# A change to a kernel

A Trainium2 kernel in raw Bass. Each change is traced through the code before it is run; then its result is given, and at the end why.

## The inputs

From the reference program:

~~~python
D_MODEL = 1024
BATCH = 1
SEQ = 512
DEPTH = 1
DEC_BATCH = 1
DEC_SEQ = 64
PAST_LEN = 512
CHUNK = 64
N_META = 16
EPS = 1e-6
ATT_HEADS = 8
ATT_KV_HEADS = 4
ATT_HEAD_DIM = 64
ATT_GROUP = ATT_HEADS // ATT_KV_HEADS
ATT_WIDTH = ATT_HEADS * ATT_HEAD_DIM
ATT_KV_WIDTH = ATT_KV_HEADS * ATT_HEAD_DIM
Q_BLOCK = 128
FORGET_BIAS_INIT = 3.0
HG_HEADS = 4
HG_KEY_DIM = 128
HG_VAL_DIM = 128
HG_KEY_WIDTH = HG_HEADS * HG_KEY_DIM
HG_VAL_WIDTH = HG_HEADS * HG_VAL_DIM
MIX_WIDTH = ATT_WIDTH + HG_VAL_WIDTH
IN_SPLITS = (ATT_WIDTH, ATT_KV_WIDTH, ATT_KV_WIDTH, ATT_HEADS,
             HG_KEY_WIDTH, HG_KEY_WIDTH, HG_VAL_WIDTH, HG_VAL_WIDTH)
IN_OFFSETS = tuple(int(o) for o in np.cumsum((0,) + IN_SPLITS))
IN_WIDTH = IN_OFFSETS[-1]
PEER_HEADS = 8
PEER_N_KEYS = 128
PEER_N_EXPERTS = PEER_N_KEYS * PEER_N_KEYS
PEER_TOPK = 16
PEER_HALF = 128
PEER_QUERY_DIM = 2 * PEER_HALF
PEER_TOKEN_BLOCK = 256
kernel_name = "fox_hgrn2_peer_streaming_step"
def setup_inputs(seed: int = 0) -> dict:
    key = jax.random.key(seed)
    ks = jax.random.split(key, 19)
    f32 = jnp.float32
    def nrm(k, shape, scale):
        return jax.random.normal(k, shape, f32) * scale
    return {
        "x_prompt": nrm(ks[0], (BATCH, SEQ, D_MODEL), 1.0),
        "x_sample": nrm(ks[1], (DEC_BATCH, DEC_SEQ, D_MODEL), 1.0),
        "cache_k": nrm(ks[2], (DEPTH, DEC_BATCH, PAST_LEN, ATT_KV_HEADS, ATT_HEAD_DIM), 1.0),
        "cache_v": nrm(ks[3], (DEPTH, DEC_BATCH, PAST_LEN, ATT_KV_HEADS, ATT_HEAD_DIM), 1.0),
        "cache_logf": jax.nn.log_sigmoid(FORGET_BIAS_INIT + nrm(ks[4], (DEPTH, DEC_BATCH, PAST_LEN, ATT_HEADS), 1.0)),
        "state_hgrn": nrm(ks[5], (DEPTH, DEC_BATCH, HG_HEADS, HG_KEY_DIM, HG_VAL_DIM), 0.5),
        "meta_tokens": nrm(ks[6], (N_META, D_MODEL), 1.0),
        "w_in": nrm(ks[7], (DEPTH, D_MODEL, IN_WIDTH), D_MODEL ** -0.5),
        "b_forget": FORGET_BIAS_INIT + nrm(ks[8], (DEPTH, ATT_HEADS), 0.1),
        "hg_lb_logits": nrm(ks[9], (DEPTH + 1, HG_KEY_WIDTH), 0.5),
        "hg_norm_gain": 1.0 + nrm(ks[10], (DEPTH, HG_VAL_WIDTH), 0.02),
        "w_out": nrm(ks[11], (DEPTH, MIX_WIDTH, D_MODEL), MIX_WIDTH ** -0.5),
        "norm1_gain": 1.0 + nrm(ks[12], (DEPTH, D_MODEL), 0.02),
        "norm2_gain": 1.0 + nrm(ks[13], (DEPTH, D_MODEL), 0.02),
        "peer_w_query": nrm(ks[14], (DEPTH, D_MODEL, PEER_HEADS * PEER_QUERY_DIM), D_MODEL ** -0.5),
        "peer_sub_keys": nrm(ks[15], (DEPTH, PEER_HEADS, 2, PEER_N_KEYS, PEER_HALF), PEER_HALF ** -0.5),
        "peer_expert_u": nrm(ks[16], (DEPTH, PEER_N_EXPERTS, D_MODEL), D_MODEL ** -0.5),
        "peer_expert_v": nrm(ks[17], (DEPTH, PEER_N_EXPERTS, D_MODEL), PEER_HEADS ** -0.5),
        "final_norm_gain": 1.0 + nrm(ks[18], (D_MODEL,), 0.02),
    }
def setup_inputs(seed=0):
    import zlib
    import numpy as np
    out = dict(_drawn_inputs(seed))
    spreads = {}
    factors = {'cache_logf': 10.075, 'hg_norm_gain': 3.152, 'final_norm_gain': 8.407, 'norm2_gain': 3.485}
    for name, (base, spread) in spreads.items():
        noise = np.random.default_rng([zlib.crc32(name.encode()), seed]).standard_normal(out[name].shape)
        drawn = base * np.exp(spread * noise) if base else spread * noise
        out[name] = __import__('jax').numpy.asarray(drawn.astype(out[name].dtype))
    for name, factor in factors.items():
        out[name] = (out[name] * factor).astype(out[name].dtype)
    return out
~~~

## The kernel

This version passes the check below. Parts that the changes do not touch are left out, as marked.

~~~python
from contextlib import ExitStack
import concourse.bass as bass
from concourse import mybir
F32 = mybir.dt.float32
I32 = mybir.dt.int32
U32 = mybir.dt.uint32
ALU = mybir.AluOpType
ACT = mybir.ActivationFunctionType
AX_X = mybir.AxisListType.X
P = 128
D = 1024
DC = D // P
EPS = 1e-6
N_META = 16
N_SAMPLE = 64
SEQ = 512
PAST = 512
TILES = 1 + SEQ // P
HEADS = 8
KV_HEADS = 4
KV_W = 256
HD = 64
HG = 4
HK = 128
HW = HG * HK
IN_W = 3080
FG0 = 1024
GROUP_COLS = [0, 512, 1032, 1544, 2056, 2568]
G_Q, G_KV, G_HQ, G_HF, G_HI, G_HGATE = range(6)
FIRST_ORDER = [G_HQ, G_HF, G_HI, G_HGATE, G_Q, G_KV]
LATER_ORDER = [G_HQ, G_HF, G_HGATE, G_KV, G_Q, G_HI]
# ... lines 32 to 36 left out
SLOTS = PH * TOPK
GROUP = 16
S_GROUPS = SLOTS // 2 // GROUP
T_GROUPS = SLOTS // GROUP
GROUPS = S_GROUPS + (TILES - 1) * T_GROUPS
RING = 17
RING_D = 8
STRIP, QUAD = 32, 4
TABLES = 3
PARTS = TILES - 2
WO_RING = 5
LEVELS = [64, 32, 16, 8, 4, 2, 1]
NL = len(LEVELS)
# ... lines 50 to 62 left out
META0 = 64
# ... lines 64 to 66 left out
C_ID, C_FOLD, C_TRI, C_TRIS, C_MASK, C_IOTA = 0, 128, 256, 384, 512, 640
C_LEV = C_IOTA + TOPK
def build(nc, x_prompt, x_sample, cache_kt, cache_v, cache_logf, state_hgrn, meta_tokens, w_in,
# ... lines 70 to 73 left out
    with ExitStack() as ctx:
        def sb(name, shape, dt=F32):
            return ctx.enter_context(nc.sbuf_tensor(name, shape, dt))
        def sem(name):
            return ctx.enter_context(nc.semaphore(name))
        PA, PB, PC, PD = [ctx.enter_context(nc.psum_tensor(n, [P, D], F32)) for n in ("PA", "PB", "PC", "PD")]
# ... lines 80 to 94 left out
        ident = consts[:, C_ID:C_ID + P]
# ... lines 96 to 101 left out
        h2 = sb("h2", [P, D])
        rows = sb("rows", [P, D])
        rows_t = sb("rows_t", [P, D])
        w1 = sb("w1", [P, 2048])
        w2 = sb("w2", [P, 2048])
# ... lines 107 to 120 left out
        lev = sb("lev", [P, TILES * D])
# ... lines 122 to 155 left out
        staged_act, staged_dve, stored, dve_step, act_step = (sem(n) for n in (
            "staged_act", "staged_dve", "stored", "dve_step", "act_step"))
# ... lines 158 to 161 left out
        sc_done, sc_max, p_done, pt_done, pt_evac, o_done, att_done = (sem(n) for n in (
# ... lines 163 to 165 left out
        gram_done, at_ready, ho_done, ho_evac, st_done, st_new, mix_ready = (sem(n) for n in (
            "gram_done", "at_ready", "ho_done", "ho_evac", "st_done", "st_new", "mix_ready"))
        mixt_done, mixt_evac, x1_ready, h2_ready, x1_saved, h2t_done, h2t_evac = (sem(n) for n in (
# ... lines 169 to 173 left out
        v_free, vdiag_done, y_part_ready, y_part_saved = (sem(n) for n in (
            "v_free", "vdiag_done", "y_part_ready", "y_part_saved"))
        b_in, u_free, gelu_done, wgt_done = (sem(n) for n in (
            "b_in", "u_free", "gelu_done", "wgt_done"))
        mask_hgain_in, masks_ready, h2_copied, h2_doubled, wo_used = (sem(n) for n in (
# ... lines 179 to 192 left out
        def problems(t):
# ... lines 194 to 196 left out
            return [(0, N_SAMPLE, k_sample, SAMPLE_KEYS, past + [(PAST, N_SAMPLE)]),
                    (META0, N_META, k_prompt, N_META, [(0, N_META)])]
        def value_rows(t, q0, block, n, g):
            cols = slice(HD * g, HD * (g + 1))
            if t or q0 == META0:
                return v_pr[0:n, block, cols]
            if block < PAST // P:
                return rows_t[:, KV_W * block + HD * g:KV_W * block + HD * (g + 1)]
            return act[0:n, SV + HD * g:SV + HD * (g + 1)]
        def sums_in_of(t):
            return 4 + (1 + t if t else 0)
        def heads_before(t):
            return HEADS * sum(len(problems(i)) for i in range(t))
# ... lines 210 to 216 stand in the diff
        for place, n in ITEM_PLACES:
            item_plan[place] = list(range(n_items, n_items + n))
            sigmoid_plan[place] = last_items
# ... lines 220 to 227 left out
        def w_group(n):
            first = GROUP_COLS[(FIRST_ORDER + LATER_ORDER)[n]]
# ... lines 230 to 232 left out
        def columns_of(t):
            first = (S_GROUPS + T_GROUPS * (t - 1)) * GROUP
            return range(first, first + SLOTS) if t else range(SLOTS // 2)
# ... lines 236 to 240 left out
        def blocks_of(t):
            for c in range(strips_of(t)):
                for q in range(P // STRIP):
                    row, col = (c * STRIP, q * STRIP) if t else (q // 2 * N_SAMPLE + c * STRIP, q % 2 * STRIP)
# ... lines 245 to 273 left out
        for t in range(1, TILES + 1):
            for place in [place for place, _ in DOT_PLACES + NEXT_PLACES] + ["end", "last", "rest"]:
                of_keys, of_values = dots_at.get((t, place), ()), values_at.get((t, place), ())
                quads = len(of_values) // QUAD
                for i in range(max(1, quads)):
                    for k in of_keys[len(of_keys) * i // max(1, quads):len(of_keys) * (i + 1) // max(1, quads)]:
                        u_place[k] = len(order)
                        order.append((t, k, None))
# ... lines 282 to 287 stand in the diff
            return ap.rearrange("p (a two m) -> p a two m", two=2, m=m)
        block = ctx.enter_context(nc.Block())
        @block.sync
        def _(sp):
            sp.dma_start(gain_1, norm1_gain[0].partition_broadcast(P)).then_inc(gain_in, 16)
            sp.wait_ge(x_clear, 1)
            sp.dma_start(xt[0:N_SAMPLE, :], x_sample[0]).then_inc(x_in, 16)
            sp.dma_start(xt[META0:META1, :], meta_tokens).then_inc(x_in, 16)
# ... lines 296 to 308 left out
            for par in range(2):
                sp.dma_start(k_sample[0:HD, par:HEADS:2, 0:PAST], cache_kt).then_inc(past_in, 16)
# ... lines 311 to 318 left out
            sp.dma_start(w1[:, 0:(NL + 1) * P], constants[:, C_LEV:C_LEV + (NL + 1) * P]).then_inc(mask_hgain_in, 16)
# ... lines 320 to 324 left out
            sp.dma_start(v_pr[0:N_META, 0, :], act[META0:META1, SV:SV + KV_W]).then_inc(past_in, 16)
            sp.wait_ge(staged_dve, 4)
            for of_sample, of_prompt, at, n in ((new_k_sample, new_k_prompt, SK, KV_W),
                                                (new_v_sample, new_v_prompt, SV, KV_W),
                                                (new_logf_sample, new_logf_prompt, SLF, HEADS)):
                sp.dma_start(of_sample, act[0:N_SAMPLE, at:at + n]).then_inc(first_stored, 16)
                sp.dma_start(of_prompt[0:N_META], act[META0:META1, at:at + n]).then_inc(first_stored, 16)
# ... lines 332 to 337 left out
            for row, n0, first, n in ((k_sample[96:97], 0, 0, SAMPLE_KEYS), (q_sums, 0, PAST, N_SAMPLE),
                                      (k_prompt[96:97], 0, SAMPLE_KEYS, N_META), (q_sums, META0, SAMPLE_KEYS, N_META)):
                sp.dma_start(row[:, :, n0:n0 + n], sums_dram[:, first:first + n].unsqueeze(0)).then_inc(sums_in, 16)
# ... lines 341 to 343 left out
            sp.dma_start(k_prompt[96:97, :, N_META:PROMPT_KEYS], sums_dram[:, meta:meta + SEQ].unsqueeze(0)).then_inc(sums_in, 16)
            for t in range(TILES):
                if t:
                    sp.wait_ge(sc_done, heads_before(t))
                    first = meta + P * (t - 1)
                    sp.dma_start(q_sums, sums_dram[:, first:first + P].unsqueeze(0)).then_inc(sums_in, 16)
# ... lines 350 to 354 left out
                sp.wait_ge(at_ready, HG * (t + 1))
                if t:
                    sp.dma_start(xm, x_prompt[0, (t - 1) * P:t * P, :]).then_inc(x2_in, 16)
                else:
                    sp.dma_start(xm[0:N_SAMPLE, :], x_sample[0]).then_inc(x2_in, 16)
                    sp.dma_start(xm[META0:META1, :], meta_tokens).then_inc(x2_in, 16)
                def load_w_out(c):
                    slot, src = c % WO_RING, w_out[0] if c < DC else peer_w_query[0, :, D:2 * D]
                    sp.dma_start(w_out_sb[:, slot, :], src[c % DC * P:(c % DC + 1) * P, :]).then_inc(wo_in[slot], 16)
                sp.wait_ge(ho_done, HG * (t + 1))
# ... lines 365 to 375 left out
                if t == 0:
                    sp.wait_ge(st_new, 1)
                    sp.dma_start(new_state_sample.rearrange("h k v -> k h v"),
                                 state[:, 1, :].rearrange("p (h v) -> p h v", h=HG)).then_inc(state_saved, 16)
                if t > 1:
                    sp.wait_ge(y_part_ready, t - 1)
# ... lines 382 to 393 stand in the diff
            sp.wait_ge(h2_copied, TILES)
            sp.dma_start(rows[:, :], final_norm_gain.partition_broadcast(P)).then_inc(gain_in, 16)
# ... lines 396 to 399 left out
            sp.wait_ge(y_part_saved, 16 * PARTS)
            sp.wait_ge(sc_done, heads_before(TILES))
            sp.dma_start(y_part, y_dram.rearrange("t p n -> p t n")).then_inc(y_part_in, 16)
            for t in range(TILES):
# ... lines 404 to 406 left out
                else:
                    sp.dma_start(y_sample[0], x1_all[0:N_SAMPLE, 0:D]).then_inc(y_saved, 16)
# ... lines 409 to 411 left out
        def _(pool):
# ... lines 413 to 422 left out
            for buf, first, end, value in ((qa, 64, P, 0.0), (lev, 64, P, 0.0), (k_pr, 64, P, 0.0), (qa, 96, 97, -1.0),
                                           (lev, 64, 65, 1.0), (k_pr, 64, 65, 1.0), (state[:, 0, :], 0, P, 0.0)):
                pool.memset(buf[first:end, :], value).then_inc(cleared, 1)
# ... lines 426 to 428 left out
            def link(ins):
                steps[0] += 1
                ins.then_inc(pool_step, 1)
                pool.wait_ge(pool_step, steps[0])
            def store(at, src, n=512):
                pool.dma_start(staged.rearrange("t p n -> p t n")[:, :, at:at + n], src).then_inc(stored, 16)
            def to_prompt(out, src):
                pool.dma_start(out[N_META:N_META + SEQ].rearrange("(t p) n -> p t n", p=P), src).then_inc(stored, 16)
# ... lines 437 to 449 left out
            for g, group in enumerate(LATER_ORDER):
# ... lines 451 to 457 left out
                if group == G_HQ:
                    pool.tensor_tensor(buf_a, buf_a, buf_b, ALU.mult).then_inc(later_done, 1)
                    pool.wait_ge(later_done, 1)
                    pool.dma_start(staged.rearrange("t p n -> p t n")[:, :, SHQ:SHQ + 512], buf_a).then_inc(hq_stored, 16)
                elif group == G_HF:
# ... lines 463 to 465 left out
                    pool.tensor_scalar(buf_d, buf_c, -1.0, 1.0, ALU.mult, ALU.add).then_inc(later_hf, 1)
                    pool.wait_ge(later_hf, 1)
                    store(SHK, buf_d)
                elif group == G_HGATE:
                    pool.tensor_tensor(buf_e, buf_e, buf_f, ALU.mult).then_inc(later_done, 1)
# ... lines 471 to 491 left out
            def slot_free(i):
# ... lines 493 to 495 left out
                if k is not None:
                    pool.wait_ge(u_free, k + 1)
# ... lines 498 to 510 left out
        def _(eng):
            steps = [0]
            def link(ins):
                steps[0] += 1
                ins.then_inc(act_step, 1)
                eng.wait_ge(act_step, steps[0])
# ... lines 517 to 524 left out
            eng.activation(h2[:, :], PA[:, :], ACT.Copy).then_inc(ht_evac, 1)
# ... lines 526 to 531 left out
            def later_evac_of(t):
                eng.wait_ge(later_turned, t + 1)
                eng.activation(xt_all[:, t, :], PA[:, :], ACT.Copy).then_inc(later_evac, 1)
            eng.wait_ge(proj_done, 1)
            eng.activation(w2[:, 0:512], PC[:, 0:512], ACT.Exp, scale=-1.0).then_inc(e_done, 1)
            eng.wait_ge(proj_done, 2)
            eng.activation(w2[:, 512:1024], PC[:, 512:1024], ACT.Exp, scale=-1.0).then_inc(e_done, 1)
            eng.wait_ge(proj_done, 3)
            eng.activation(act[:, SHI:SHI + 512], PD[:, 0:512], ACT.Copy).then_inc(staged_act, 1)
            later_evac_of(0)
            eng.wait_ge(proj_done, 4)
            eng.activation(w2[:, 1024:1536], PD[:, 512:1024], ACT.Exp, scale=-1.0).then_inc(e_done, 1)
            eng.wait_ge(f_ready, 1)
            eng.activation(act[:, SHL:SHL + 512], w2[:, 512:1024], ACT.Ln).then_inc(staged_act, 1)
            later_evac_of(1)
            eng.wait_ge(proj_done, 5)
            eng.activation(act[:, SQ:SQ + 512], PB[:, 0:512], ACT.Copy).then_inc(staged_act, 1)
            later_evac_of(2)
            eng.wait_ge(proj_done, 6)
            eng.activation(act[:, SK:SK + 512], PB[:, 512:1024], ACT.Copy).then_inc(staged_act, 1)
            later_evac_of(3)
            def item_evacs(t, place):
                if t:
                    return
                for n in item_plan[place]:
                    eng.wait_ge(item_done, n + 1)
                    psum = PD[:, 512 * (n % 2):512 * (n % 2) + 512]
                    if n == 0:
                        eng.activation(later_u, psum[:, 0:LATER * HEADS].rearrange("p (t n) -> p t n", n=HEADS),
                                       ACT.Copy).then_inc(item_evac, 1)
# ... lines 562 to 584 left out
            def strip_weights(t):
                eng.wait_ge(wgt_done, t + 1)
                first = columns_of(t)[0]
# ... lines 588 to 605 left out
            def gelu(t):
                cols = columns_of(t)
                eng.wait_ge(u_free, cols[-1] + 1)
                eng.activation(dots_all[:, cols[0]:cols[-1] + 1], dots_all[:, cols[0]:cols[-1] + 1],
                               ACT.Gelu).then_inc(gelu_done, 1)
            for t in range(TILES):
# ... lines 612 to 614 left out
                eng.activation(qa[0:HD, :], PA[0:HD, :], ACT.Copy, scale=SCALE).then_inc(q_ready, 1)
# ... lines 616 to 619 left out
                def exponentials(a, q, h):
                    _, m, _, n, _ = q
                    eng.wait_ge(sc_max, a + 1)
                    if a >= 2:
# ... lines 624 to 643 stand in the diff
                        eng.wait_ge(att_done, 1)
                    for h in range(HEADS):
                        exponentials(a + h, q, h)
                        if h:
                            turned(a + h - 1, q)
                        if n_q == 0:
                            diagonals(t, f"head{h}")
                        item_evacs(t, ("head", "meta")[n_q] + str(h))
                    turned(a + HEADS - 1, q)
                    a += HEADS
                eng.wait_ge(hg_in, t + 1)
                eng.activation(w1[:, 0:D], PA[:, :], ACT.Copy).then_inc(hg_in_evac, 1)
                eng.activation(w1[:, D:D + HW], PB[:, 0:HW], ACT.Copy).then_inc(hg_in_evac, 1)
# ... lines 657 to 659 left out
                exps = lev[:, first_level(t) * HW:(NL + 2) * HW]
                eng.activation(exps, exps, ACT.Exp).then_inc(lev_exp, 1)
                eng.wait_ge(ke_done, t + 1)
                eng.activation(w2[:, 0:HW], PB[:, HW:2 * HW], ACT.Copy).then_inc(ke_evac, 1)
                for place in ("masks", "gram1", "gram2"):
                    diagonals(t, place)
                    item_evacs(t, place)
                if t:
# ... lines 668 to 676 stand in the diff
                eng.wait_ge(mixt_done, t + 1)
                eng.activation(rows_t[:, :], PA[:, :], ACT.Copy).then_inc(mixt_evac, 1)
                inverse_root(1)
                diagonals(t, "rows")
                eng.wait_ge(h2t_done, t + 1)
                eng.activation(rows_t[:, :], PA[:, :], ACT.Copy).then_inc(h2t_evac, 1)
                eng.wait_ge(pq_done, t + 1)
                nq = P if t else N_SAMPLE
                eng.activation(w1[0:nq, 0:D], PB[0:nq, :], ACT.Copy).then_inc(pq_evac, 1)
                diagonals(t, "pq0")
                eng.wait_ge(wo_used, 2 * DC * (t + 1))
                eng.activation(w1[0:nq, D:2 * D], PC[0:nq, :], ACT.Copy).then_inc(pq_evac, 1)
                diagonals(t, "pq1")
                for n, psum in enumerate((PB, PC)):
                    eng.wait_ge(qt_done, 2 * t + n + 1)
                    eng.activation(queries_t[n].rearrange("p (m q) -> p m q", q=P)[:, :, 0:nq],
                                   psum[:, :].rearrange("p (m q) -> p m q", q=P)[:, :, 0:nq],
                                   ACT.Copy).then_inc(qt_evac, 1)
                diagonals(t, "top")
# ... lines 696 to 705 stand in the diff
            inverse_root(PARTS)
            diagonals(TILES, "rest")
            inverse_root(2)
        @block.tensor
        def _(pe):
# ... lines 711 to 750 left out
            def project_items(t, place):
                if t:
                    return
                for n in item_plan[place]:
                    if n >= 2:
                        pe.wait_ge(item_evac, n - 1)
                    psum = PD[:, 512 * (n % 2):512 * (n % 2) + 512]
# ... lines 758 to 766 left out
            def weighted_quads(psum, t, place):
                for n in values_at.get((t, place), ())[::QUAD]:
                    tile, first = value_of(n)
# ... lines 770 to 774 left out
                    for i in range(QUAD):
                        at = v_place[n + i]
                        pe.wait_ge(row_in[at % RING], 16 * (at // RING + 1))
                    pe.wait_ge(vdiag_done, n + QUAD)
                    for half in range(2):
                        for i in range(QUAD):
                            c, at = (first + i) % strips, (n + i) % RING_D
# ... lines 782 to 787 left out
            for t in range(TILES):
# ... lines 789 to 821 left out
                def scores(a, q, h):
                    q0, m, keys, n, _ = q
                    if n > 512 or h == 0:
                        pe.wait_ge(p_done, a)
                    else:
                        pe.wait_ge(p_done, a - 1)
                    for k0 in range(0, n, 512):
                        k1 = min(n, k0 + 512)
                        last = pe.matmul(score_psum(a, n)[0:m, k0:k1], qa[:, h * P + q0:h * P + q0 + m],
                                         keys[:, h, k0:k1], start=True, stop=True)
                    last.then_inc(sc_done, 1)
                def turn_probs(a, q):
                    q0, m, _, _, blocks = q
                    pe.wait_ge(p_done, a + 1)
                    if a:
# ... lines 837 to 850 stand in the diff
                a = heads_before(t)
                for n_q, q in enumerate(problems(t)):
                    if n_q:
                        pe.wait_ge(att_done, 1)
                        pe.wait_ge(later_logf, 1)
                        for i in range(LATER):
                            last = pe.matmul(PC[0:HEADS, D - SEQ + i * P:D - SEQ + (i + 1) * P], later_f[:, i, :],
                                             consts[:, C_TRI:C_TRI + P], start=True, stop=True)
                        last.then_inc(sums_done, 1)
                    for h in range(HEADS):
                        scores(a + h, q, h)
                        if h:
                            turn_probs(a + h - 1, q)
                        if n_q == 0:
                            weighted_quads(PD, t, f"head{h}")
                        project_items(t, ("head", "meta")[n_q] + str(h))
                        if h:
                            values(a + h - 1, q, h - 1)
                    turn_probs(a + HEADS - 1, q)
# ... lines 870 to 873 left out
                for h in range(HG):
                    cols = slice(h * HK, (h + 1) * HK)
                    pe.matmul(PA[:, cols], act[:, SHL + h * HK:SHL + (h + 1) * HK], tri, start=True, stop=True)
                for h in range(HG):
                    pe.transpose(PA[:, HW + h * HK:HW + (h + 1) * HK], act[:, SHQ + h * HK:SHQ + (h + 1) * HK], ident)
                for h in range(HG):
                    last = pe.transpose(PB[:, h * HK:(h + 1) * HK], act[:, SHK + h * HK:SHK + (h + 1) * HK], ident)
# ... lines 881 to 885 left out
                for h in range(HG):
                    last = pe.transpose(PB[:, HW + h * HK:HW + (h + 1) * HK],
                                        lev[:, NL * HW + h * HK:NL * HW + (h + 1) * HK], ident)
                last.then_inc(ke_done, 1)
                weighted_quads(PD, t, "masks")
                project_items(t, "masks")
# ... lines 892 to 900 stand in the diff
                    pe.matmul(psum[:, NL * P:(NL + 1) * P], w1[:, D + h * HK:D + (h + 1) * HK],
                              w1[:, HW + h * HK:HW + (h + 1) * HK], start=True, stop=True).then_inc(gram_done, 1)
# ... lines 903 to 912 stand in the diff
                    pe.wait_ge(st_new, ends_before(t))
                for h in range(HG):
# ... lines 915 to 920 left out
                outputs(HG - 1)
# ... lines 922 to 936 left out
                def streamed(c, out, n):
                    slot = c % WO_RING
                    per_tile = len(range(slot, 2 * DC, WO_RING))
                    pe.wait_ge(wo_in[slot], 16 * (per_tile * t + c // WO_RING + 1))
# ... lines 941 to 949 left out
                pe.wait_ge(h2_ready, t + 1)
                for c in range(DC):
                    last = pe.transpose(PA[:, c * P:(c + 1) * P], rows[:, c * P:(c + 1) * P], ident)
# ... lines 953 to 956 left out
                nq = P if t else N_SAMPLE
                pe.wait_ge(x1_ready, t + 1)
                for half in range(2):
                    for c in range(DC):
                        last = pe.matmul(PB[0:nq, half * 512:half * 512 + 512], rows_t[:, c * P:c * P + nq],
                                         w_query_sb[:, c, half * 512:half * 512 + 512], start=(c == 0), stop=(c == DC - 1))
# ... lines 963 to 968 stand in the diff
                for n, psum in enumerate((PB, PC)):
                    pe.wait_ge(pq_evac, 2 * t + n + 1)
                    for m in range(PH):
                        i = n * PH + m
                        last = pe.transpose(psum[:, m * P:m * P + nq], w1[0:nq, i * P:(i + 1) * P], ident[0:nq, 0:nq])
                    last.then_inc(qt_done, 1)
                pe.wait_ge(keys_in, 16 * (t + 1))
                for n, psum in enumerate((PA, PB)):
# ... lines 977 to 989 left out
        def _(eng):
            steps = [0]
            def link(ins):
                steps[0] += 1
                ins.then_inc(dve_step, 1)
                eng.wait_ge(dve_step, steps[0])
            roots = [0]
            def inverse_root(n, width):
                roots[0] += 1
                x, y, z = ss[:, 0:n], rstd[:, 0:n], newton[:, 0:n]
                eng.tensor_scalar(x, x, 1.0 / width, EPS, ALU.mult, ALU.add).then_inc(square_ready, 1)
# ... lines 1001 to 1013 left out
            eng.scalar_tensor_tensor(out=rows[:, :], in0=xt[:, :], scalar=rstd[:, 0:1], in1=gain_1,
                                     op0=ALU.mult, op1=ALU.mult).then_inc(h_ready, 1)
# ... lines 1016 to 1035 left out
            eng.tensor_tensor(fg_u, PA[:, 0:HEADS], b_fg, ALU.add).then_inc(fg_used, 1)
            eng.wait_ge(fg_used, 1)
            eng.scalar_tensor_tensor(out=fg_a, in0=fg_u, scalar=-1.0, in1=fg_u, op0=ALU.mult, op1=ALU.max).then_inc(fg_abs, 1)
# ... lines 1039 to 1046 left out
            eng.tensor_tensor(act[:, SHQ:SHQ + 512], PC[:, 0:512], w2[:, 0:512], ALU.mult).then_inc(staged_dve, 1)
# ... lines 1048 to 1053 left out
            eng.tensor_scalar(act[:, SHK:SHK + 512], f, -1.0, 1.0, ALU.mult, ALU.add).then_inc(staged_dve, 1)
            eng.wait_ge(e_done, 3)
            sigmoid(w2[:, 1024:1536])
            eng.tensor_tensor(act[:, SHG:SHG + 512], PD[:, 512:1024], w2[:, 1024:1536],
                              ALU.mult).then_inc(staged_dve, 1)
            eng.wait_ge(mask_hgain_in, 32)
            eng.tensor_copy(level_masks[:, :], w1[:, 0:(NL + 1) * P]).then_inc(masks_ready, 1)
            eng.wait_ge(masks_ready, 1)
            def item_sigmoids(t, place):
                if t:
                    return
                for n in sigmoid_plan[place]:
                    if n == 0 or not with_sigmoid(group_of(n)[0]):
                        continue
                    g, i = group_of(n)
                    e = {G_HQ: buf_b, G_HF: buf_c, G_HGATE: buf_f}[LATER_ORDER[g]][:, i, :]
                    eng.wait_ge(item_evac, n + 1)
# ... lines 1071 to 1084 stand in the diff
            def weights(t):
                cols = columns_of(t)
                eng.wait_ge(gelu_done, t + 1)
                w = dots_all[:, cols[0]:cols[-1] + 1]
                eng.tensor_tensor(w, w, gate_all[:, cols[0]:cols[-1] + 1], ALU.mult).then_inc(wgt_done, 1)
            for t in range(TILES):
                eng.wait_ge(qk_turned, t + 1)
                turned = PB[0:HD, 0:KV_HEADS * P].rearrange("p (g q) -> p g q", q=P)
                eng.wait_ge(cleared, 7)
                for par in range(2):
                    if t:
                        first = N_META + P * (t - 1)
                        eng.tensor_copy(k_prompt[0:HD, par:HEADS:2, first:first + P], turned).then_inc(k_ready, 1)
                    else:
                        link(eng.tensor_copy(k_sample[0:HD, par:HEADS:2, PAST:SAMPLE_KEYS], turned[:, :, 0:N_SAMPLE]))
                        eng.tensor_copy(k_prompt[0:HD, par:HEADS:2, 0:N_META],
                                        turned[:, :, META0:META1]).then_inc(k_ready, 1)
                if t == 0:
# ... lines 1103 to 1107 left out
                    eng.tensor_copy(sums_first[:, SAMPLE_KEYS:SAMPLE_KEYS + N_META],
                                    PC[0:HEADS, PAST + P:PAST + P + N_META]).then_inc(sums_ready, 1)
# ... lines 1110 to 1114 left out
                for n_q, (q0, m, _, n, _) in enumerate(problems(t)):
# ... lines 1116 to 1126 left out
                    for h in range(HEADS):
                        eng.wait_ge(sc_done, a + 1)
                        psum = score_psum(a, n)
                        for k0 in ([n - m] if n // 512 == (n - m) // 512 or n <= 512 else [n - m, 512]):
                            k1 = 512 if (n > 512 and k0 < 512) else n
                            j = k0 - (n - m)
                            link(eng.tensor_tensor(psum[0:m, k0:k1], psum[0:m, k0:k1],
                                                   consts[0:m, C_MASK + j:C_MASK + j + k1 - k0], ALU.add))
                        link(eng.tensor_reduce(negmax[0:m, h:h + 1], psum[0:m, 0:n], AX_X, ALU.max))
                        eng.tensor_scalar(negmax[0:m, h:h + 1], negmax[0:m, h:h + 1], -1.0, None,
                                          ALU.mult).then_inc(sc_max, 1)
# ... lines 1138 to 1140 left out
                        item_sigmoids(t, ("head", "meta")[n_q] + str(h))
                    eng.wait_ge(p_done, a)
                    link(eng.reciprocal(psums[0:m, :], psums[0:m, :]))
# ... lines 1144 to 1153 stand in the diff
                sums = w1[:, 0:HW]
                sums_h = sums.rearrange("p (h q) -> p h q", h=HG)
                if t == 0:
                    link(eng.memset(lev[:, NL * HW:(NL + 1) * HW], 0.0))
                for l in range(first_level(t), NL):
                    m = LEVELS[l]
                    out, src = halves(lev[:, l * HW:(l + 1) * HW], HW // (2 * m), m), halves(sums, HW // (2 * m), m)
                    mid = src[:, :, 0, m - 1:m].to_broadcast([P, HW // (2 * m), m])
                    eng.tensor_tensor(out[:, :, 0, :], mid, src[:, :, 0, :], ALU.subtract)
                    eng.tensor_tensor(out[:, :, 1, :], src[:, :, 1, :], mid, ALU.subtract)
                to_end = lev[:, NL * HW:(NL + 1) * HW].rearrange("p (h q) -> p h q", h=HG)
# ... lines 1165 to 1168 left out
                eng.tensor_copy(lev[:, (NL + 1) * HW:(NL + 2) * HW], sums).then_inc(lev_ready, 1)
# ... lines 1170 to 1179 left out
                eng.tensor_tensor(lev[:, NL * HW:(NL + 1) * HW], lev[:, NL * HW:(NL + 1) * HW], keys, ALU.mult)
                from_start = lev[:, (NL + 1) * HW:(NL + 2) * HW]
                if ends_before(t):
                    eng.wait_ge(st_new, ends_before(t))
                for i, (_, r0, n, _) in enumerate(ends(t)):
                    link(eng.tensor_copy(e_end[:, HG * i:HG * (i + 1)],
                                         from_start.rearrange("p (h q) -> p h q", h=HG)[:, :, r0 + n - 1]))
                eng.tensor_tensor(from_start, from_start, queries, ALU.mult).then_inc(lev_mul, 1)
                some_dots(t, "masks")
                item_sigmoids(t, "masks")
                for h in range(HG):
# ... lines 1191 to 1197 stand in the diff
                                      AX_X, ALU.add).then_inc(at_ready, 1)
                    eng.wait_ge(at_ready, HG * t + h + 1)
                    if h in (1, 2):
                        some_dots(t, f"gram{h}")
                for i, (which, _, _, psum) in enumerate(ends(t)):
                    eng.wait_ge(ho_done, HG * (t + 1))
                    eng.wait_ge(st_done, ends_before(t) + i + 1)
                    for h in range(HG):
                        s = state[:, which, h * HK:(h + 1) * HK]
                        last = eng.scalar_tensor_tensor(out=s, in0=s, scalar=e_end[:, HG * i + h:HG * i + h + 1],
                                                        in1=psum[:, h * HK:(h + 1) * HK], op0=ALU.mult, op1=ALU.add)
# ... lines 1209 to 1213 left out
                eng.wait_ge(ho_evac, t + 1)
# ... lines 1215 to 1224 left out
                eng.tensor_tensor(rows[:, HW:2 * HW], o, act[:, SHG:SHG + HW], ALU.mult).then_inc(mix_ready, 1)
# ... lines 1226 to 1231 left out
                eng.tensor_tensor(xm[0:n, :], xm[0:n, :], PB[0:n, :], ALU.add).then_inc(x1_ready, 1)
# ... lines 1233 to 1236 left out
                eng.scalar_tensor_tensor(out=rows[:, :], in0=xm, scalar=rstd[:, 0:1], in1=gain_2,
                                         op0=ALU.mult, op1=ALU.mult).then_inc(h2_ready, 1)
# ... lines 1239 to 1288 left out
                first = columns_of(t)[0]
                if t >= TABLES:
                    eng.wait_ge(v_free, values_before(t - TABLES + 1))
                for row, col, to_row, to_col in blocks_of(t):
                    at = t % TABLES * SLOTS + to_col
                    eng.tensor_copy(idx_v[to_row:to_row + STRIP, at:at + STRIP], e_part[0][row:row + STRIP, col:col + STRIP])
                eng.tensor_copy(idx_all[:, first:first + n], e_part[0][:, 0:n]).then_inc(chosen, 1)
# ... lines 1296 to 1298 left out
                eng.tensor_tensor(gate_all[:, first:first + n].rearrange("p (h k) -> p h k", k=TOPK), gates,
                                  gsum[:, 0:ph].unsqueeze(2).to_broadcast([P, ph, TOPK]), ALU.mult).then_inc(top_done, 1)
# ... lines 1301 to 1303 left out
            def finish(t0, t1):
# ... lines 1305 to 1310 left out
                for t in range(t0, t1):
                    x1 = x1_all[:, t * D:(t + 1) * D]
                    eng.scalar_tensor_tensor(out=x1, in0=x1, scalar=rstd[:, t - t0:t - t0 + 1], in1=rows[:, :],
                                             op0=ALU.mult, op1=ALU.mult).then_inc(y_ready, 1)
# ... lines 1315 to 1369 left out
~~~

## The check

Each version is built for the chip and then run in the instruction-level simulator with its race detector on. The run must end, and the outputs must be finite and agree with the reference within bounds. A version can fail by a data race, a semaphore race, a deadlock, NaN or inf, wrong values, a read of memory that it has not written, or a refusal by the build. The simulator fills memory that was never written with NaN and refuses most reads of bytes that still belong to an earlier tile.

## Change 1, to the kernel above

~~~diff
--- before.py
+++ after.py
@@ -210,7 +210,7 @@
         def first_level(t):
             return 0 if t else 1
         def ends(t):
-            return [(0, 0, P, PC)] if t else [(1, 0, N_SAMPLE, PC), (0, META0, N_META, PB)]
+            return [(0, 0, P, PB[:, HW:2 * HW])] if t else [(1, 0, N_SAMPLE, PC), (0, META0, N_META, PB)]
         def ends_before(t):
             return sum(len(ends(i)) for i in range(t))
         item_plan, sigmoid_plan, n_items, last_items = {}, {}, 0, []
@@ -282,6 +282,17 @@
                     for n in of_values[i * QUAD:(i + 1) * QUAD]:
                         v_place[n] = len(order)
                         order.append((t, None, n))
+        h2_dots = PC
+        def turned_psum(t, i):
+            if t < TILES - 1:
+                return PB[:, i * P:(i + 1) * P]
+            return PB[:, (i - 1) * P:i * P] if i else PA[:, 5 * P:6 * P]
+        def attended(t):
+            return PB[:, HW:2 * HW] if t else PC[:, 0:HW]
+        def gram_psum(t, h):
+            return PA if t else (PA, PB)[h % 2]
+        def recurrent(t):
+            return PB[:, 0:HW] if t else PC[:, HW:2 * HW]
         def score_psum(a, n):
             return PA[:, 0:n] if n > 512 else PA[:, 512 * (a % 2):512 * (a % 2) + n]
         def halves(ap, n, m):
@@ -382,12 +393,13 @@
                     sp.dma_start(y_dram[t - 2], h2[:, :]).then_inc(y_part_saved, 16)
                 sp.wait_ge(x1_ready, t + 1)
                 sp.dma_start(x1_dram[t], xm).then_inc(x1_saved, 16)
+                if t == 0:
+                    sp.wait_ge(h2_ready, 1)
+                    for first in (0, N_SAMPLE):
+                        sp.dma_start(h2[first:first + N_SAMPLE, :], rows[0:N_SAMPLE, :]).then_inc(h2_doubled, 16)
                 for c in range(DC + WO_RING, 2 * DC):
                     sp.wait_ge(wo_used, 2 * DC * t + c - WO_RING + 1)
                     load_w_out(c)
-                if t == 0:
-                    sp.wait_ge(h2_copied, 1)
-                    sp.dma_start(h2[N_SAMPLE:P, :], rows[0:N_SAMPLE, :]).then_inc(h2_doubled, 16)
             sp.wait_ge(st_new, ends_before(TILES))
             sp.dma_start(new_state_prompt.rearrange("h k v -> k h v"),
                          state[:, 0, :].rearrange("p (h v) -> p h v", h=HG)).then_inc(state_saved, 16)
@@ -624,20 +636,21 @@
                         eng.wait_ge(pt_done, a - 1)
                     eng.activation(w1[0:m, D * (a % 2):D * (a % 2) + n], score_psum(a, n)[0:m, :], ACT.Exp,
                                    bias=negmax[0:m, h:h + 1], accum_out=psums[0:m, h:h + 1]).then_inc(p_done, 1)
-                def turned(a, q):
+                def turned(a, q, t=t):
                     _, m, _, _, blocks = q
                     eng.wait_ge(pt_done, a + 1)
                     if a >= 2:
                         eng.wait_ge(o_done, a - 1)
-                    src = PB[:, 0:5 * P].rearrange("p (b q) -> p b q", q=P)
                     dst = w2[:, D * (a % 2):D * (a % 2) + 5 * P].rearrange("p (b q) -> p b q", q=P)
                     whole = [i for i, (_, k) in enumerate(blocks) if k == P]
                     short = [(i, k) for i, (_, k) in enumerate(blocks) if k < P][0]
                     if whole:
-                        eng.activation(dst[:, whole[0]:whole[-1] + 1, 0:m], src[:, whole[0]:whole[-1] + 1, 0:m],
+                        first = 0 if t == TILES - 1 else whole[0]
+                        src = PB[:, first * P:(first + len(whole)) * P].rearrange("p (b q) -> p b q", q=P)
+                        eng.activation(dst[:, whole[0]:whole[-1] + 1, 0:m], src[:, :, 0:m],
                                        ACT.Copy).then_inc(pt_evac, 1)
                     i, k = short
-                    eng.activation(dst[0:k, i, 0:m], src[0:k, i, 0:m], ACT.Copy).then_inc(pt_evac, 1 if whole else 2)
+                    eng.activation(dst[0:k, i, 0:m], turned_psum(t, i)[0:k, 0:m], ACT.Copy).then_inc(pt_evac, 1 if whole else 2)
                 a = heads_before(t)
                 for n_q, q in enumerate(problems(t)):
                     if n_q:
@@ -668,9 +681,11 @@
                     gelu(t - 1)
                 if t > 1:
                     eng.wait_ge(v_free, values_before(t - 1))
+                    if t > 2:
+                        eng.wait_ge(y_part_saved, 16 * (t - 2))
                     eng.activation(h2[:, :], PD[:, :], ACT.Copy).then_inc(y_part_ready, 1)
                 eng.wait_ge(ho_done, HG * (t + 1))
-                eng.activation(w1[:, 0:HW], PC[:, HW:2 * HW], ACT.Copy).then_inc(ho_evac, 1)
+                eng.activation(w1[:, 0:HW], recurrent(t), ACT.Copy).then_inc(ho_evac, 1)
                 diagonals(t, "norm")
                 item_evacs(t, "norm")
                 inverse_root(HG)
@@ -696,10 +711,9 @@
                 eng.wait_ge(less_max, t + 1)
                 gates = gate_new[:, 0:TOPK * top_heads(t)]
                 eng.activation(gates, gates, ACT.Exp).then_inc(gate_exp, 1)
-                if t > 1:
-                    eng.wait_ge(y_part_saved, 16 * (t - 1))
-                n = P if t else N_SAMPLE
-                eng.activation(h2[0:n, :], rows[0:n, :], ACT.Copy).then_inc(h2_copied, 1)
+                if t == 0:
+                    eng.wait_ge(h2_doubled, 32)
+                eng.activation(h2_dots[:, :], (rows if t else h2)[:, :], ACT.Copy).then_inc(h2_copied, 1)
             diagonals(TILES, "end")
             gelu(TILES - 1)
             diagonals(TILES, "last")
@@ -837,14 +851,14 @@
                         pe.wait_ge(pt_evac, 2 * a)
                     for i, (k0, k) in enumerate(blocks):
                         p0 = D * (a % 2) + k0
-                        last = pe.transpose(PB[0:k, i * P:i * P + m], w1[0:m, p0:p0 + k], ident[0:m, 0:m])
+                        last = pe.transpose(turned_psum(t, i)[0:k, 0:m], w1[0:m, p0:p0 + k], ident[0:m, 0:m])
                     last.then_inc(pt_done, 1)
                 def values(a, q, h):
                     q0, m, _, _, blocks = q
                     pe.wait_ge(pt_evac, 2 * (a + 1))
                     for i, (k0, k) in enumerate(blocks):
                         at = D * (a % 2) + i * P
-                        last = pe.matmul(PC[0:m, h * HD:(h + 1) * HD], w2[0:k, at:at + m],
+                        last = pe.matmul(attended(t)[0:m, h * HD:(h + 1) * HD], w2[0:k, at:at + m],
                                          value_rows(t, q0, i, k, h // (HEADS // KV_HEADS)),
                                          start=(i == 0), stop=(i == len(blocks) - 1))
                     last.then_inc(o_done, 1)
@@ -892,9 +906,11 @@
                 def grams(h):
                     if h == 1:
                         pe.wait_ge(ke_evac, t + 1)
-                    if h >= 2:
+                    if t and h:
+                        pe.wait_ge(at_ready, HG * t + h)
+                    elif h >= 2:
                         pe.wait_ge(at_ready, HG * t + h - 1)
-                    psum = (PA, PB)[h % 2]
+                    psum = gram_psum(t, h)
                     for l in range(first_level(t), NL):
                         both = lev[:, l * HW + h * HK:l * HW + (h + 1) * HK]
                         pe.matmul(psum[:, l * P:(l + 1) * P], both, both, start=True, stop=True)
@@ -903,10 +919,10 @@
                 def outputs(h):
                     pe.wait_ge(at_ready, HG * t + h + 1)
                     m = P if t else N_SAMPLE
-                    col = HW + h * HK
-                    pe.matmul(PC[:, col:col + HK], w1[:, D + HW + h * P:D + HW + (h + 1) * P],
+                    out = recurrent(t)[:, h * HK:(h + 1) * HK]
+                    pe.matmul(out, w1[:, D + HW + h * P:D + HW + (h + 1) * P],
                               act[:, SHI + h * HK:SHI + (h + 1) * HK], start=True, stop=False, skip_group_check=True)
-                    pe.matmul(PC[0:m, col:col + HK], lev[:, (NL + 1) * HW + h * HK:(NL + 1) * HW + h * HK + m],
+                    pe.matmul(out[0:m, :], lev[:, (NL + 1) * HW + h * HK:(NL + 1) * HW + h * HK + m],
                               state[:, 0 if t else 1, h * HK:(h + 1) * HK], start=False, stop=True,
                               skip_group_check=True).then_inc(ho_done, 1)
                 if t:
@@ -963,6 +979,8 @@
                 last.then_inc(pq_done, 1)
                 weighted_quads(PD, t, "pq0")
                 pe.wait_ge(ho_evac, t + 1)
+                if t:
+                    pe.wait_ge(u_free, columns_of(t - 1)[-1] + 1)
                 for c in range(DC, 2 * DC):
                     last = streamed(c, PC[0:nq, :], nq)
                 weighted_quads(PD, t, "pq1")
@@ -1071,14 +1089,12 @@
                     link(eng.tensor_scalar(e, e, 1.0, None, ALU.add))
                     eng.reciprocal(e, e).then_inc(item_sigmoid, 1)
             def dot(slot, out, free):
-                eng.scalar_tensor_tensor(out=slot, in0=slot, scalar=1.0, in1=h2[:, :], op0=ALU.mult,
+                eng.scalar_tensor_tensor(out=slot, in0=slot, scalar=1.0, in1=h2_dots[:, :], op0=ALU.mult,
                                          op1=ALU.mult, accum_out=out).then_inc(free, 1)
             def some_dots(t, place):
                 for k in dots_at.get((t, place), ()):
                     if k == columns_of(t - 1)[0]:
                         eng.wait_ge(h2_copied, t)
-                        if t == 1:
-                            eng.wait_ge(h2_doubled, 16)
                     at = u_place[k]
                     eng.wait_ge(row_in[at % RING], 16 * (at // RING + 1))
                     dot(ring[at % RING], dots_all[:, k:k + 1], u_free)
@@ -1144,10 +1160,10 @@
                     eng.wait_ge(o_done, a)
                     if t and n_q == 0:
                         eng.wait_ge(h2_copied, t)
-                        eng.wait_ge(h2_doubled, 16)
+                        eng.wait_ge(h2_doubled, 32)
                         eng.wait_ge(h2t_done, t)
                     eng.tensor_tensor(rows[q0:q0 + m, 0:HW].rearrange("p (h d) -> p h d", d=HD),
-                                      PC[0:m, 0:HW].rearrange("p (h d) -> p h d", d=HD),
+                                      attended(t)[0:m, :].rearrange("p (h d) -> p h d", d=HD),
                                       psums[0:m, :].unsqueeze(2).to_broadcast([m, HEADS, HD]),
                                       ALU.mult).then_inc(att_done, 1)
                 eng.wait_ge(hg_in_evac, 2 * (t + 1))
@@ -1191,7 +1207,7 @@
                     eng.wait_ge(gram_done, HG * t + h + 1)
                     masked = w2[:, D:2 * D]
                     c0 = first_level(t) * P
-                    link(eng.tensor_tensor(masked[:, c0:D], (PA, PB)[h % 2][:, c0:D],
+                    link(eng.tensor_tensor(masked[:, c0:D], gram_psum(t, h)[:, c0:D],
                                            level_masks[:, c0:D], ALU.mult))
                     eng.tensor_reduce(w1[:, D + HW + h * P:D + HW + (h + 1) * P],
                                       masked[:, c0:D].rearrange("p (l q) -> p q l", q=P),
~~~

### Trace

1. The hunks, in order.
- `ends`: for t>0 the state product goes to `PB[:, 512:1024]` instead of `PC`.
- New helpers: `h2_dots = PC`; `turned_psum` (PB; at t=4 block 0 goes to `PA[:, 640:768]`, the rest shift down one); `attended`, `recurrent`, `gram_psum` move t>0 work to PB bank 1, PB bank 0 and PA.
- Sync: two DMAs `rows[0:64]` to both halves of `h2` after `h2_ready>=1`; `h2_doubled` reaches 32; the `h2_copied` wait is gone.
- ACT `turned`: new sources.
- ACT: the `y_part_saved` wait moves before the PD to `h2` copy; `ho_evac` reads `recurrent(t)`.
- ACT end of tile: writes all of PC from `rows` (from `h2` at t=0).
- PE: `turn_probs`, `values`, `grams`, `outputs` use the helpers; a `u_free` wait precedes `streamed(c, PC...)`.
- DVE: `dot` reads PC; `h2_doubled` wait becomes 32; attention scale and gram mask read the new places.

2. Shapes. Each PSUM tensor is [128,1024] fp32: columns 0:512 form one 2 KiB bank, 512:1024 the next. The Trainium skill, page "PSUM — Partial Sum Buffer", states that two engines on one bank and quadrant collide even on disjoint columns, so conflicts are checked per bank. `dot` now has one PSUM input (`in1`), fp32; ACT writes fp32 to PC. Both are legal. No space grows.

3. Blocks per tile. The branch of `problems` for t>0 is left out. The keys are 16+128t, and `value_rows` puts the meta rows in `v_pr` block 0, so block 0 is the short one and blocks 1..t are whole. `turned_psum` then covers PB columns up to 256 at t=1, 512 at t=3, and 0:512 at t=4 after the shift. ACT agrees: t=3 `first=1`, `PB[:,128:512]`; t=4 `first=0`, `PB[:,0:512]`; t=0 whole=[0..3], short i=4 at `PB[:,512:640]`. So for t>0 the transposes stay in PB bank 0 and `values` writes bank 1.

4. PB bank 1 in attention. `values` writes head columns, each with `start=(i==0)`; the groups are sequential, so clearing bits loses no data. The only other engine there is DVE after `wait_ge(o_done, a)`. The earlier users of PB in the previous tile and the K transposes are ordered on lines that are left out; DVE's `turned` read is `PB[0:64,0:512]`, bank 0, as before.

5. `PA[:, 640:768]` at t=4. n=528>512, so scores occupy `PA[:,0:528]`, touching bank 1. heads_before(4)=8*(2+1+1+1)=40. PE order for h=1: `scores(41)`, `turn_probs(40)`, `values(40)`; h=2: `scores(42)`, `turn_probs(41)`.
Question: is the transpose of `turn_probs(40)` into PA bank 1 ordered against DVE's work on scores 41? `scores(41)` increments `sc_done` to 42. DVE waits `sc_done>=a+1=42`, then for n=528, m=128: n//512=1, (n-m)//512=0, so k0 runs over [400, 512]. It adds the mask on `psum[:,400:512]`, then on `psum[:,512:528]` (bank 1, read and write), then reduces `psum[:,0:528]`. PE meanwhile waits only `p_done>=41` (exponentials of head 40) and `pt_evac>=80` (turned 39), then transposes into `PA[0:16, 640:768]`. Neither wait concerns DVE on head 41; DVE waits on nothing from `turn_probs`. DVE's mask touches partitions 0:128, the transpose 0:16: same bank, quadrant 0. No edge orders them in either direction.

6. Are the waits already met? `scores(41)` itself waited `p_done>=41`. `pt_evac>=80`: ACT order is `exponentials(40)`, then `turned(39)` at the end of the previous tile came earlier still. For h=1 both waits are met at once, so the transpose issues directly behind `scores(41)`, while DVE is released by the same `sc_done`. The pair is unordered on every schedule, and close in time.

7. A second pair in that bank. ACT `turned(40)` reads `PA[0:16,640:768]` after `pt_done>=41`; in ACT order it follows `exponentials(41)`, which increments `p_done` to 42. PE `scores(42)` waits `p_done>=42`, but it follows `values(40)` on PE, which waits `pt_evac>=82`, i.e. both copies of `turned(40)`. That pair closes. ACT `exponentials(41)` reads `PA[:,0:528]` after `sc_max>=42`; its wait `pt_done>=a-1=40` does not cover `turn_probs(40)` (which makes 41). So ACT's read is unordered with that transpose too. The bytes are disjoint (512:528 against 640:768); the conflict is at bank level only.

8. Grams, t>0. All heads write PA; `grams(h)` waits `at_ready>=4t+h`, raised by the reduce of head h-1, which follows the linked mask read of PA. Closed. `outputs(h)` writes PB bank 0, last read by the `hg_in_evac` copy, ordered through DVE's `hg_in_evac` wait and `at_ready`. ACT's `ke_evac` read is bank 1. DVE's attention read of bank 1 precedes `lev` work, hence the `ke_done` transposes, on unseen lines.

9. State product in PB bank 1, t>0. `psum[:, h*128:(h+1)*128]` of a 512-wide slice stays in range. DVE reads after `ho_done` and `st_done`; ACT reads bank 0 after `ho_done`. The PE write follows `grams(1)`'s `ke_evac` wait if it lies after the grams; those lines (922 to 936) are left out, as is the wait before the output projection into PB.

10. PC as dot operand. ACT writes PC at the end of tile t, after its own `pq_evac` and `qt_evac` reads of PC, with `less_max` waits between. Dots wait `h2_copied>=t`. PE overwrites PC in `streamed` only after `u_free>=columns_of(t-1)[-1]+1`: 64 at t=1, 192 at t=2. Dots placed later than pq0 would deadlock unless DVE issues them without the queries; `DOT_PLACES` is left out. `gelu(t-1)` already waits the same count earlier in the tile, before `ho_evac`, so the dots are done by then.

11. `h2`. At t=0 both halves are written by DMA, ACT waits for 32 before reading: all 128 rows written. Earlier, `h2` was written at line 525 and read by projections long before `h2_ready`. `rows` is overwritten at t=1 after `h2_doubled>=32`. At t=2 the PD copy into `h2` is ordered behind ACT's t=0 read by semaphores: that read raises `h2_copied`, DVE waits for it before tile 1's dots and so before tile 1's `sc_max`, and ACT waits for `sc_max`; dots no longer read `h2`. t=3 waits `y_part_saved>=16`, t=4 waits 32, each covering the previous save; sync issues that save after `y_part_ready`, with no cycle. Two DMAs on `h2_doubled` are waited only at 32.

12. Weighing. Tiles 0 to 3 show no fault on printed lines. At t=4 the transpose of the short block into `PA[:,640:768]` shares bank 1, quadrant 0, with DVE's mask and reduce and ACT's exponential on the next head's scores, with no semaphore between them, for heads 40 to 46. The forecast is a PSUM bank conflict reported as a data race; a pass would need the detector to judge by bytes alone.

Verdict before the run: it fails with a data race (chance of passing: 27 in 100).

### Result

The version failed with a data race.

~~~text
PsumBankConflict: PSUM bank conflict (core 0): DVE READ(PA) and the earlier PE WRITE(PA) both use PSUM bank 1, partitions 0-31, and nothing orders them: the earlier instruction is PE instruction #1867 and engine DVE is only synchronized with PE instructions through #1866.
Prior Instruction I-9510 :  PE Matmult wait:S[pt_evac]>=80 out=[dt.float32@PA_set+640:[[1024, 16], [1, 128]]] in=[dt.float32@consts_set:[[656, 128], [1, 128]], dt.float32@w1_set:[[2048, 128], [1, 16]]] start_tensor_calc=True stop_tensor_calc=True is_transpose=True tile_size=(128, 32) tile_position=(0, 0) 
Current Instruction I-13030 : DVE TensorTensor wait:S[dve_step]>=304 out=[dt.float32@PA_set+512:[[1024, 128], [1, 16]]] in=[dt.float32@PA_set+512:[[1024, 128], [1, 16]], dt.float32@consts_set+624:[[656, 128], [1, 16]]] op=AluOpType.add  update:S[dve_step]++1
~~~

## Trying a fix

Step 5 found this fault: I-9510 is `turn_probs(40)` writing `PA+640` behind `pt_evac>=80`; I-13030 is DVE's mask at `PA+512`, for head 41. The repair makes the last tile's transposes wait for the next head's exponential, which also covers the ACT read of step 7.

~~~diff
--- before.py
+++ after.py
@@ -847,5 +847,5 @@
                 def turn_probs(a, q):
                     q0, m, _, _, blocks = q
-                    pe.wait_ge(p_done, a + 1)
+                    pe.wait_ge(p_done, min(a + 2, heads_before(TILES)) if t == TILES - 1 else a + 1)
                     if a:
                         pe.wait_ge(pt_evac, 2 * a)
~~~

At t=4 the exponential of head `a+1` follows DVE's mask and reduce through `sc_max`, so `p_done>=a+2` orders both engines before the transpose. ACT issues that exponential before `turned(a)` and needs only `pt_done>=a`, so no cycle forms. Head 47 is capped at 48. The ring of rows should stay free of a cycle, because earlier places are served first. Left-out orderings of PB bank 1 and PC remain the main risk. Chance of passing: 77 in 100.

The patched version passed the check.

The run confirms that the reported pair is ordered and that the new wait closes no cycle; it does not test the ACT read of step 7 alone, and the patched version was not run on a chip. The patch cures the fault and keeps every part of the change. It gives up overlap: the four whole blocks, which go to PB, also wait for the next head's exponential. That the ring stays free of a cycle leaned on left-out lines.

## Why change 1 failed

The deciding rule comes from the Trainium skill, page "PSUM — Partial Sum Buffer": two engines may not use one bank and quadrant at once, even on disjoint columns. That page reports error 1004 and wrong or dropped data on trn2 when the accesses overlap, so a chip can be harmed too, whenever this unordered pair overlaps in time. Before the change every transpose of `turn_probs` went to PB, away from the scores.

The trace in hindsight. The forecast was right; step 5 named the reported pair. Step 7's closure of the pair with `scores(42)` holds. Its second fault, ACT's `exponentials(41)` against the same transpose, was not reported; the patched version orders it too, because the transpose now waits for that exponential. Step 3 inferred block order from left-out lines; the 16-row transpose at column 640 confirms it. Its last sentence, that for t>0 the transposes stay in PB bank 0, is true at t=4 only of the whole blocks: the short block goes to PA, as steps 1 and 5 say. Steps 4, 8, 9 and 10 leaned on left-out lines; the patched version's pass settles them for the simulator only. The message settles step 12's doubt: conflicts are judged per bank and quadrant.

To carry over. When a change moves a PE output into spare columns of a PSUM tensor that another engine is using, compute the 2 KiB bank and the 32-partition quadrants of both ranges for every tile, and check that semaphores order the PE write against each access by another engine to the same bank and quadrant, including accesses released by the PE instruction just before it.
